# A change to a kernel

A Trainium2 kernel in raw Bass. Each change is traced through the code before it is run; then its result is given, and at the end why.

## The inputs

From the reference program:

~~~python
D_MODEL = 1024
BATCH = 1
SEQ = 256
DEPTH = 1
A_HEADS = 8
A_HEAD_DIM = 64
A_WIDTH = A_HEADS * A_HEAD_DIM
MOBA_BLOCK = 256
MOBA_TOPK = 3
MOBA_Q_CHUNK = 32
B_HEADS = 8
B_NOPE = 64
B_ROPE = 32
B_V = 64
B_WIDTH = B_HEADS * B_V
Q_LORA = 256
KV_LORA = 128
MLA_Q_BLOCK = 128
PEER_HEADS = 8
PEER_NKEYS = 128
PEER_EXPERTS = PEER_NKEYS * PEER_NKEYS
PEER_HALF = 128
PEER_QDIM = 2 * PEER_HALF
PEER_TOPK = 16
PEER_TOKEN_CHUNK = 128
ROPE_THETA = 10000.0
RMS_EPS = 1e-6
IN_WIDTHS = (A_WIDTH, A_WIDTH, A_WIDTH, Q_LORA, KV_LORA, B_ROPE, D_MODEL, D_MODEL)
IN_TOTAL = 3 * A_WIDTH + Q_LORA + KV_LORA + B_ROPE + 2 * D_MODEL
DEPTH_2 = 2
PLE_DIM = 256
N_EVEN = (DEPTH_2 + 1) // 2
N_ODD = DEPTH_2 // 2
A_WIDTH_2 = D_MODEL // 2
A_GROUPS = 4
A_GROUP_DIM = A_WIDTH_2 // A_GROUPS
A_CHUNK = 128
B_HEADS_2 = 4
B_HEAD_DIM = (D_MODEL // 2) // B_HEADS_2
B_WIDTH_2 = B_HEADS_2 * B_HEAD_DIM
B_CONV = 4
B_CHUNK = 64
C_HEADS = 8
C_HEAD_DIM = D_MODEL // (2 * C_HEADS)
Q_BLOCK = 128
def setup_inputs(seed=0):
    out = dict(first_inputs(seed))
    for name, value in second_inputs(seed + 1).items():
        if name != "x":
            out[name + "_2"] = value
    return out
def setup_inputs(seed=0):
    import zlib
    import numpy as np
    out = dict(_drawn_inputs(seed))
    spreads = {}
    factors = {'mix_norm_g': 7.725,
     'q_norm_g': 8.0,
     'kv_norm_g': 8.0,
     'ffn_norm_g': 26.08,
     'gmlp_v_gain_2': 3.643,
     'gdn_a_log_2': 3.092,
     'attn_q_gain_2': 2.991,
     'attn_k_gain_2': 3.301,
     'diff_lambda_2': 5.582,
     'ln_ple_2': 5.002}
    for name, (base, spread) in spreads.items():
        noise = np.random.default_rng([zlib.crc32(name.encode()), seed]).standard_normal(out[name].shape)
        drawn = base * np.exp(spread * noise) if base else spread * noise
        out[name] = __import__('jax').numpy.asarray(drawn.astype(out[name].dtype))
    for name, factor in factors.items():
        out[name] = (out[name] * factor).astype(out[name].dtype)
    return out
~~~

## The kernel

This version passes the check below. Parts that the changes do not touch are left out, as marked.

~~~python
from contextlib import ExitStack
import math
import numpy as np
import concourse.bass as bass
from concourse import mybir
F32 = mybir.dt.float32
F32R = mybir.dt.float32r
BF16 = mybir.dt.bfloat16
U32 = mybir.dt.uint32
I32 = mybir.dt.int32
ACT = mybir.ActivationFunctionType
ALU = mybir.AluOpType
AX_X = mybir.AxisListType.X
P = 128
SEQ, D = 256, 1024
NT = SEQ // P
# ... lines 17 to 25 left out
PE_H, NKEYS, TOPK = 8, 128, 16
# ... lines 27 to 35 left out
AHEAD = 3
# ... lines 37 to 54 left out
def chunk_plan():
    plan, first = [], {}
    def rows(name, src, blocks, c0, width):
        first[name] = len(plan)
        plan.extend((src, "row", k, c0, width) for k in blocks)
    def cols(name, src, blocks):
        first[name] = len(plan)
# ... lines 62 to 78 left out
    for layer in range(2):
# ... lines 80 to 83 left out
        first[f"mlp{layer}"] = len(plan)
        for f in range(D_FF // P + 1):
            if f < D_FF // P:
                plan.append((f"w_mlp1_{layer}", "col", f, 0, D))
# ... lines 88 to 90 left out
        rows(f"gate{layer}", f"w_gate_{layer}", range(KD), 0, D)
    return plan, first
PLAN, FIRST = chunk_plan()
GROUPS = ["qk", "vc", "ga", "gb", "qup", "kvup", "br_a", "br_b", "wout", "v", "zba", "uv", "out_e",
# ... lines 95 to 100 stand in the diff
LOOPS.update({FIRST[f"mlp{n}"] + MLP_SKIP: MLP_ROUNDS for n in range(2)})
SOLVE = [
    ("a", "kbT", "kT", -1), ("aT", "kT", "kbT", -1),
    ("N2", "N1T", "N1", 1), ("N2T", "N1", "N1T", 1),
# ... lines 105 to 122 left out
    for name, count in signals:
# ... lines 124 to 153 left out
def program(nc, ins, out):
    ctx = ExitStack()
    with ctx:
        base = -(-nc.sbuf_base // 32) * 32
        def at(name, offset, shape, dtype=F32):
            return nc.alloc_sbuf_tensor_at(name, shape, dtype, offset=base + offset)
        sems = {}
        def sem(name):
            name = SHARED.get(name, (name, 0))[0]
            if name not in sems:
                sems[name] = ctx.enter_context(nc.semaphore(name))
            return sems[name]
        def upto(name, value):
            return value + SHARED.get(name, (name, 0))[1]
        KB = 1024
        BIG, HT, MISC = 48 * KB, 176 * KB, 192 * KB
        w_raw = at("w_raw", 0, [P, RING, 1024])
        w_hi = at("w_hi", 16 * KB, [P, RING, 1024], F32R)
        w_lo = at("w_lo", 32 * KB, [P, RING, 1024], F32R)
        hT_hi = at("hT_hi", HT, [P, KD, SEQ], F32R)
        hT_lo = at("hT_lo", HT + 8 * KB, [P, KD, SEQ], F32R)
        misc_at = [MISC]
        def small(name, shape, dtype=F32):
            size = (2 if dtype == BF16 else 4) * int(np.prod(shape[1:]))
            t = at(name, misc_at[0], shape, dtype)
            misc_at[0] += -(-size // 32) * 32
            return t
        ident = small("ident", [P, P])
# ... lines 182 to 196 stand in the diff
        masks = at("masks", GT_AT, [P, 6, P])
        ones = at("ones", HOT2 + 3 * KB + KB // 2, [P, P])
        dist = at("dist", IS1, [P, 3 * P])
        ss = small("ss", [P, 2, 2])
        ms = small("ms", [P, 2])
        rstd = small("rstd", [P, 2])
        minus_half = small("minus_half", [P, 16])
        gsum = small("gsum", [P, 8])
        gvar = small("gvar", [P, 8])
        kdf = small("kdf", [P, 8])
        epsc = small("epsc", [P, 1])
        rows_f = small("rows_f", [P, N_FREQ])
        pos_i = small("pos_i", [P, 2], I32)
        pos_f = small("pos_f", [P, 2])
# ... lines 211 to 250 left out
        act_e = big("act_e", 0, [P, NKEYS, SEQ])
# ... lines 252 to 255 left out
        tk_v = big("tk_v", 105, [P, NT, 16, TOPK])
        tk_i = big("tk_i", 107, [P, NT, 16, TOPK], U32)
        tk_if = big("tk_if", 109, [P, NT, 16, TOPK])
        tk_bv = big("tk_bv", 111, [P, NT, PE_H, TOPK])
# ... lines 260 to 263 left out
        tk_sel = big("tk_sel", 118, [P, 2, NT, PE_H, TOPK])
        tk_e = big("tk_e", 96, [P, PE_H, TOPK, TOPK])
        W_hi = at("W_hi", HT, [P, 4, SEQ], F32R)
        W_lo = at("W_lo", HT + 12 * KB, [P, 4, SEQ], F32R)
# ... lines 268 to 327 left out
        x_dram = ins["x"].rearrange("(t p) d -> p t d", p=P)
        out_dram = out.rearrange("(t p) d -> p t d", p=P)
        x_spill = nc.dram_tensor("x_spill", [P, NT * D], F32).ap()
        acc = [ctx.enter_context(nc.psum_tensor(f"acc{i}", [P, 512], F32)) for i in range(4)]
# ... lines 332 to 337 stand in the diff
            if kind == "col":
                return ins[name][b]
            return ins[name][b * P:(b + 1) * P, c0:c0 + width]
        def splits_of(j):
# ... lines 342 to 355 left out
        def acc_full(eng, g, bank):
            if bank < 3:
                eng.wait_ge(sem("acc_full"), 3 * GROUPS.index(g) + bank + 1)
            else:
                used(eng, last_of[g])
        def used(eng, j, i=0):
            eng.wait_ge(sem(f"used{j % RING}"), upto(f"used{j % RING}", j // RING + i + 1))
        @block.sync
        def _(sp):
            sp.dma_start(X[:, 0, :], x_dram[:, 0, :]).then_inc(sem("x0_in"), 16)
            sp.dma_start(cols[:, :], ins["cols"]).then_inc(sem("cols_in"), 16)
            def load(j, src=None, i=0):
                s = j % RING
                use = j // RING + i
                if j >= RING:
                    sp.wait_ge(sem(f"hi{s}"), upto(f"hi{s}", use))
                    sp.wait_ge(sem(f"lo{s}"), upto(f"lo{s}", use))
                width = PLAN[j][4]
                sp.dma_start(w_raw[:, s, 0:width], src_of(j) if src is None else src).then_inc(
                    sem(f"raw{s}"), 16)
            j = 0
            while j < len(PLAN):
                if j == RING:
                    sp.dma_start(pos_i[:, :], ins["positions"]).then_inc(sem("pos_in"), 16)
                    sp.dma_start(rows_f[:, :], ins["freqs"].to_broadcast([P, N_FREQ])).then_inc(
                        sem("freq_in"), 16)
                if j == FIRST["query"] + 8:
                    sp.wait_ge(sem("ev_wout"), upto("ev_wout", 4))
# ... lines 384 to 393 stand in the diff
                        sem("rows_in"), 16)
                for layer in range(2):
                    if j == FIRST[f"ple{layer}"]:
                        mixed = "ev_out_o" if layer else "ev_out_e"
                        sp.wait_ge(sem(mixed), upto(mixed, 4))
                        sp.dma_start(p_raw[:, :, :], ins["p"][layer]).then_inc(sem("p_in"), 16)
                if j in LOOPS:
                    with sp.Fori(0, LOOPS[j]) as i:
                        for q in range(4):
                            name, kind, b = PLAN[j + q][:3]
                            n = i * (PLAN[j + 4 + q][2] - b) + b
                            src = ins[name][n] if kind == "col" else ins[name][bass.ds(n * P, P), :]
# ... lines 406 to 410 left out
            sp.wait_ge(sem("x_ple1"), upto("x_ple1", 4))
            sp.dma_start(out_dram, X[:, :, :]).then_inc(sem("stored"), 16)
            sp.wait_ge(sem("stored"), 16)
            sp.wait_ge(sem("x_spilled"), 16)
        @block.tensor
        def _(pe):
            mm = nc.tensor.matmul
# ... lines 418 to 427 stand in the diff
                            pe.wait_ge(sem(freed), upto(freed, 2 * t + n + 1))
                        mm(o, hi(t), w_hi[:, s, a:b], start=first, stop=False)
                        mm(o, hi(t), w_lo[:, s, a:b], start=False, stop=False)
                        m = mm(o, lo(t), w_hi[:, s, a:b], start=False, stop=last)
                        if last and 2 * t + n < 3:
                            m.then_inc(sem("acc_full"), 1)
                m.then_inc(sem(f"used{s}"), 1)
            def row_group(g, freed, hi=None, lo=None, blocks=None, norm=None, before=None,
                          stream=None):
                j0 = FIRST[g]
                hi = hi or (lambda k: lambda t: hT_hi[:, k, t * P:(t + 1) * P])
                lo = lo or (lambda k: lambda t: hT_lo[:, k, t * P:(t + 1) * P])
                count = last_of[g] - j0 + 1
                for k in range(count):
# ... lines 442 to 449 left out
            def col_chunk(j, i, bank, norm=None):
                s = j % RING
                chunk_in(j, i)
                wh = w_hi[:, s, :].rearrange("p (k n) -> p k n", k=KD)
                wl = w_lo[:, s, :].rearrange("p (k n) -> p k n", k=KD)
                o = col[bank][:, 0:SEQ]
                for k in range(KD):
                    if norm is not None:
                        block_in(norm, k)
                    mm(o, wh[:, k, :], hT_hi[:, k, :], start=k == 0, stop=False)
                    mm(o, wh[:, k, :], hT_lo[:, k, :], start=False, stop=False)
                    m = mm(o, wl[:, k, :], hT_hi[:, k, :], start=False, stop=k == KD - 1)
                m.then_inc(sem(f"used{s}"), 1)
# ... lines 463 to 474 left out
            def fills(name, banks, n0=0):
                for b, parts in enumerate(banks):
                    if b + n0 >= 2:
                        pe.wait_ge(sem(name + "_E"), upto(name + "_E", b + n0 - 1))
                    for c, src in parts:
                        rows_, n = src.shape[1], src.shape[0]
                        m = pe.transpose(mb[b % 2][0:rows_, c:c + n], src, ident[:, :])
                    m.then_inc(sem(name + "_T"), 1)
# ... lines 483 to 518 left out
            def scores(u):
# ... lines 520 to 523 left out
                mm(col[u % 2][:, P:3 * P], q[:, P:2 * P], k, start=True, stop=True).then_inc(
                    sem("scores"), 1)
            def causal_fills(u, probs, done, freed):
                if u >= 2:
                    pe.wait_ge(sem(freed), upto(freed, u - 1))
# ... lines 529 to 531 left out
                m.then_inc(sem(done), 1)
            def values(u, pt, v, o, done):
                mm(o(0), pt[:, 0:P], v(0), start=True, stop=True)
                mm(o(1), pt[:, P:2 * P], v(0), start=True, stop=False)
                mm(o(1), pt[:, 2 * P:3 * P], v(1), start=False, stop=True).then_inc(sem(done), 1)
# ... lines 537 to 563 left out
            pe.wait_ge(sem("merged"), 4)
# ... lines 565 to 568 left out
            for n in range(16):
                if n >= 2:
                    pe.wait_ge(sem("qp"), n - 1)
                col_chunk(FIRST["query"] + n, 0, n % 2, norm=1 if n == 0 else None)
            pe.wait_ge(sem("keys_in"), 16)
            pe.wait_ge(sem("qp"), 16)
            for t in range(NT):
                for b in range(4):
                    f = 4 * t + b
                    if f >= 2:
                        pe.wait_ge(sem("sc"), f - 1)
                    for q in range(4):
                        n = 4 * b + q
# ... lines 582 to 639 stand in the diff
                    pe.wait_ge(sem("conv"), n - 1)
                col_chunk(FIRST["qkv_e"] + n, 0, n % 2, norm=2 if n == 0 else None)
            def token_major():
                pe.wait_ge(sem("silu"), 12)
                fills("tok", [[(h * P, QKVF[:, 4 * m + h, t * P:(t + 1) * P]) for h in range(G_H)]
# ... lines 645 to 649 left out
            for t in range(NT):
                if t == 0:
                    pe.wait_ge(sem("g_ready"), upto("g_ready", 1))
                mm(mb[t][:, 0:G_H], masks[:, 2, :], stat[:, 16 + 4 * t:20 + 4 * t], start=True,
# ... lines 654 to 795 left out
            def scores1(w):
# ... lines 797 to 801 left out
                mm(col[w % 2][:, P:3 * P], q[:, P:2 * P], k, start=True, stop=True).then_inc(
# ... lines 803 to 818 left out
            for part in range(2):
                pe.wait_ge(sem("o1"), upto("o1", part + 1))
# ... lines 821 to 828 left out
        def _(act):
            f = nc.scalar.activation
            counts = {}
            def then(ins, name):
                counts[name] = counts.get(name, 0) + 1
                ins.then_inc(sem(name), 1)
                act.wait_ge(sem(name), upto(name, counts[name]))
            def split(j, i=0):
                s = j % RING
                act.wait_ge(sem(f"raw{s}"), upto(f"raw{s}", (j // RING + 1 + i) * 16))
                if j >= RING:
                    used(act, j - RING, i)
                w = PLAN[j][4] if j < len(PLAN) else D
                f(w_hi[:, s, 0:w], w_raw[:, s, 0:w], ACT.Copy).then_inc(sem(f"hi{s}"), 1)
            done = [0]
# ... lines 844 to 855 left out
            def norm_T(n, ahead=None):
                norms[0] += 1
                act.wait_ge(sem("rstd"), NT * (norms[0] + (n >= 2)))
                f(XN[:, 1, :], X[:, 1, :], ACT.Copy, scale=rstd[:, 1:2]).then_inc(sem("xn1"), 1)
                if ahead:
                    split_to(ahead)
                for k in range(KD):
                    if k % 2 == 0:
                        act.wait_ge(sem("xnT"), 4 * n + k // 2 + 1)
                    f(hT_hi[:, k, :], norm_banks[k // 2][:, (k % 2) * SEQ:(k % 2 + 1) * SEQ],
                      ACT.Copy, scale=cols[:, 8 * n + k:8 * n + k + 1]).then_inc(sem("hT_hi"), 1)
            def evacuate(g, dst, func, ev):
                for t in range(NT):
                    for n in range(2):
                        acc_full(act, g, 2 * t + n)
                        o = dst(t, n)
                        f(o, acc[2 * t + n][:, 0:o.shape[1]], func).then_inc(sem(ev), 1)
            halves = lambda m: lambda t, n: m[:, t, n * 512:(n + 1) * 512]
            def stream_hi(name, fills=range(4)):
                for b in fills:
                    act.wait_ge(sem(name + "_T"), upto(name + "_T", b + 1))
                    f(hT_hi[:, 2 * b:2 * b + 2, :].rearrange("p k s -> p (k s)"), mb[b % 2][:, :],
                      ACT.Copy).then_inc(sem(name + "_H"), 1)
# ... lines 879 to 907 left out
            for b in range(4):
                act.wait_ge(sem("qa_T"), upto("qa_T", b + 1))
                f(QTA[:, 2 * b:2 * b + 2, :].rearrange("p a s -> p (a s)"), mb[b % 2][:, :],
                  ACT.Copy).then_inc(sem("qa_E"), 1)
            for b in range(1, 8, 2):
                act.wait_ge(sem("qb_T"), upto("qb_T", b + 1))
                f(QTB[0:B_DK, 2 * b:2 * b + 2, :].rearrange("p a s -> p (a s)"), mb[1][0:B_DK, :],
                  ACT.Copy).then_inc(sem("qb_A"), 1)
            def copy_probs(u, dst, full, free, n, signal):
# ... lines 917 to 919 left out
                f(dst[:, n % 2, :], mb[n % 2][:, 0:3 * P], ACT.Copy).then_inc(sem(signal), 1)
# ... lines 921 to 937 left out
            norm(1, "ev_wout")
            norm_T(1)
            for n in range(16):
                split_to(FIRST["query"] + n + 4)
                used(act, FIRST["query"] + n)
                f(QPT[:, n, :], col[n % 2][:, 0:SEQ], ACT.Copy).then_inc(sem("qp"), 1)
            for b in range(8):
# ... lines 945 to 1002 stand in the diff
            norm(2, "ev_v")
            norm(3, "x_final")
            norm_T(2)
            for n in range(12):
# ... lines 1007 to 1010 left out
            for t in range(NT):
                acc_full(act, "zba", 2 * t)
                f(Z[:, t, :], acc[2 * t][:, :], ACT.Silu).then_inc(sem("ev_zba"), 1)
                acc_full(act, "zba", 2 * t + 1)
                f(stat[:, 8 * t:8 * t + 8], acc[2 * t + 1][:, 0:8], ACT.Copy).then_inc(
# ... lines 1016 to 1022 left out
            act.wait_ge(sem("sp"), upto("sp", 1))
            f(stat[:, 48:56], stat[:, 48:56], ACT.Exp).then_inc(sem("sp_exp"), 1)
            act.wait_ge(sem("sp"), upto("sp", 2))
# ... lines 1026 to 1036 left out
            for t in range(NT):
                acc_full(act, "uv", 2 * t)
                f(UV[:, t, 0:512], acc[2 * t][:, :], ACT.Gelu_apprx_tanh).then_inc(sem("ev_uv"), 1)
# ... lines 1040 to 1070 left out
            for n in range(1, 8, 2):
                act.wait_ge(sem("fT_T"), upto("fT_T", n + 1))
                f(fT[:, n % 4, n // 4, :, :].rearrange("p h d -> p (h d)"), mb[1][:, :],
                  ACT.Copy).then_inc(sem("fT_A"), 1)
# ... lines 1075 to 1077 left out
            for s, (result, _, _, _) in enumerate(SOLVE):
# ... lines 1079 to 1082 left out
                for t in range(NT):
                    if result in PLAIN:
                        n = NT * s + t
                        act.wait_ge(sem("sv"), n + 1)
                        f(plain[result][:, t, :, :].rearrange("p h f -> p (h f)"),
                          (acc + col)[n % 6][:, :], ACT.Copy).then_inc(sem("sv_A"), 1)
# ... lines 1089 to 1096 left out
            def mlp(layer):
                j0 = FIRST[f"mlp{layer}"]
                f0 = layer * D_FF // P
                def relu2(blk, j, i, s):
# ... lines 1101 to 1103 left out
                    f(H_r[:, s, :], col[s][:, 0:SEQ], ACT.Relu).then_inc(sem("relu"), 1)
# ... lines 1105 to 1141 left out
            def squares1(part):
                act.wait_ge(sem("pv1"), 4 * part + 4)
# ... lines 1144 to 1172 left out
        def _(pool):
            g = nc.gpsimd
            counts = {}
            def then(ins, name):
                counts[name] = counts.get(name, 0) + 1
                ins.then_inc(sem(name), 1)
                pool.wait_ge(sem(name), upto(name, counts[name]))
# ... lines 1180 to 1190 left out
            g.iota(iota_row[:, :], [[1, P]], base=0, channel_multiplier=0,
                   allow_small_or_imprecise_dtypes=True).then_inc(sem("iota"), 1)
            def rest(j, i=0):
                s = j % RING
                pool.wait_ge(sem(f"hi{s}"), upto(f"hi{s}", j // RING + 1 + i))
                if j >= RING:
                    used(pool, j - RING, i)
                w = PLAN[j][4]
# ... lines 1199 to 1206 stand in the diff
                           allow_small_or_imprecise_dtypes=True).then_inc(sem("iota"), 1)
                then(g.memset(ones[:, :], 1.0), "ones")
                def within(m, size):
                    v = masks[:, m, :].rearrange("p (b f) -> p b f", f=size)
# ... lines 1211 to 1236 left out
            def row_rstd():
                for t in range(NT):
                    r = slice(t, t + 1)
                    pool.wait_ge(sem("ss"), 4 * norms[0] + 2 * t + 2)
                    then(g.tensor_tensor(ms[:, r], ss[:, t, 0:1], ss[:, t, 1:2], ALU.add), "ms")
                    then(g.tensor_scalar(ms[:, r], ms[:, r], EPS, None, ALU.add), "ms")
                    g.tensor_tensor(rstd[:, r], ms[:, r], minus_half[:, r], ALU.pow).then_inc(
# ... lines 1244 to 1250 left out
            def delta_and_gmlp_maps():
# ... lines 1252 to 1263 left out
                for t in range(NT):
                    for m in range(M_G):
                        i = 4 * t + m
                        x = UV[:, t, 512 + m * P:512 + (m + 1) * P]
                        last = g.tensor_scalar(x, x, gsum[:, i:i + 1], gvar[:, i:i + 1], ALU.add,
# ... lines 1269 to 1324 left out
        def _(dve):
            v = nc.vector
            counts = {}
            def then(ins, name="dve"):
                counts[name] = counts.get(name, 0) + 1
                ins.then_inc(sem(name), 1)
                dve.wait_ge(sem(name), upto(name, counts[name]))
# ... lines 1332 to 1334 left out
            def over(ap, shape, axis):
                return ap.unsqueeze(axis).to_broadcast(shape)
            def hi_lo(hi, lo, src, name):
                then(v.tensor_copy(hi, src))
                then(v.tensor_tensor(lo, src, hi.bitcast(F32), ALU.subtract), name)
# ... lines 1340 to 1346 left out
            def norm_T(n, between=None):
# ... lines 1348 to 1353 left out
                for k in range(KD):
                    if k % 2 == 0:
                        dve.wait_ge(sem("hT_hi"), KD * n + k + 2)
                    v.scalar_tensor_tensor(
                        out=hT_lo[:, k, :], in0=norm_banks[k // 2][:, (k % 2) * SEQ:(k % 2 + 1) * SEQ],
                        scalar=cols[:, 8 * n + k:8 * n + k + 1], in1=hT_hi[:, k, :].bitcast(F32),
                        op0=ALU.mult, op1=ALU.subtract).then_inc(sem("hT"), 1)
            def stream_T(name, fills=range(4)):
                for b in fills:
                    dve.wait_ge(sem(name + "_H"), upto(name + "_H", b + 1))
                    k = slice(2 * b, 2 * b + 2)
                    v.tensor_tensor(hT_lo[:, k, :].rearrange("p k s -> p (k s)"), mb[b % 2][:, :],
                                    hT_hi[:, k, :].bitcast(F32).rearrange("p k s -> p (k s)"),
                                    ALU.subtract).then_inc(sem(name + "_E"), 1)
# ... lines 1368 to 1379 left out
            def residual(g, old=X):
                for t, n, a in banks(g):
                    c = slice(n * 512, (n + 1) * 512)
                    v.tensor_tensor(X[:, t, c], a[:, :], old[:, t, c], ALU.add).then_inc(
# ... lines 1384 to 1486 left out
            for t, n, a in banks("br_b"):
                c = slice(n * 512, (n + 1) * 512)
# ... lines 1489 to 1491 left out
                go(v.tensor_tensor(M[:, t, c], M[:, t, c], M2[:, t, c], ALU.add), "merged")
            stream_T("m")
            residual("wout")
            norm_T(1)
            def top16(values, index, scores, rest):
                then(v.max(values[:, 0:8], scores))
                then(v.max_index(index[:, 0:8], values[:, 0:8], scores))
# ... lines 1499 to 1514 stand in the diff
            then(v.tensor_scalar(tk_pa[:, 0], tk_bp[:, :, :, :], 4, None, ALU.logical_shift_right))
# ... lines 1516 to 1530 stand in the diff
                                         AX_X, ALU.add))
            bv = tk_bv[:, :, :, :].rearrange("p t h k -> p (t h) k")
            then(v.tensor_copy(stat[:, 0:16], bv[:, :, 0]))
            then(v.tensor_tensor(bv, bv, over(stat[:, 0:16], [P, 16, TOPK], 2), ALU.subtract),
                 "best")
            dve.wait_ge(sem("best_exp"), upto("best_exp", 1))
            then(v.tensor_reduce(stat[:, 16:32], bv, AX_X, ALU.add))
# ... lines 1538 to 1609 stand in the diff
                gated_lo(NKEYS - 2 + q, q + 2)
            dve.wait_ge(sem("x_back"), 16)
            residual("v", XB)
            dve.wait_ge(sem("rows_in"), 16)
            for t in range(NT):
                row_rstd(t)
                for h in range(2):
                    c = slice(h * 512, (h + 1) * 512)
# ... lines 1618 to 1646 left out
            then(v.tensor_scalar(u, e, 1.0, None, ALU.add), "sp")
# ... lines 1648 to 1788 left out
            def mlp(layer):
                j0 = FIRST[f"mlp{layer}"]
                f0 = layer * D_FF // P
                def squares(blk, s):
# ... lines 1793 to 1795 left out
                    v.tensor_tensor(H_lo[:, s, :], H_q[:, s, :], H_hi[:, s, :].bitcast(F32),
                                    ALU.subtract).then_inc(sem("H"), 1)
# ... lines 1798 to 1806 left out
            def gated_projection(layer, n):
                norm_T(n, between=lambda: evac(f"ple{layer}", half(G2)))
                for b in range(5):
# ... lines 1810 to 1813 left out
                    if b:
                        dve.wait_ge(sem("dve"), counts["dve"] - (b < 4))
                        t, c = (b - 1) // 2, slice(((b - 1) % 2) * 512, ((b - 1) % 2 + 1) * 512)
                        v.tensor_tensor(X[:, t, c], X[:, t, c], G2[:, t, c], ALU.add).then_inc(
# ... lines 1818 to 1823 left out
            dve.wait_ge(sem("iota"), 4)
# ... lines 1825 to 1858 left out
            def heads_out1(part):
                for t in range(NT):
                    dve.wait_ge(sem("o1_r"), upto("o1_r", NT * part + t + 1))
# ... lines 1862 to 1901 left out
def kernel(**inputs):
# ... lines 1903 to 1917 left out
    keys = np.stack([a["peer_sub_keys_1"][0], a["peer_sub_keys_2"][0]], 1)
# ... lines 1919 to 1960 left out
~~~

## The check

Each version is built for the chip and then run in the instruction-level simulator with its race detector on. The run must end, and the outputs must be finite and agree with the reference within bounds. A version can fail by a data race, a semaphore race, a deadlock, NaN or inf, wrong values, a read of memory that it has not written, or a refusal by the build. The simulator fills memory that was never written with NaN and refuses most reads of bytes that still belong to an earlier tile.

## Change 1, to the kernel above

~~~diff
--- before.py
+++ after.py
@@ -95,6 +95,9 @@
           "mlp0", "ple0", "gate0", "q1", "k1", "v1", "out_o", "mlp1", "ple1", "gate1"]
 U0, V0 = FIRST["u"], FIRST["v"]
 HALF = NKEYS // 2
+QUAD = 4
+STEPS = SEQ // QUAD
+LOOPED = HALF - 4
 MLP_SKIP = 3
 MLP_ROUNDS = (D_FF // P - 2) // 2
 LOOPS = {U0: NKEYS // 4, V0: NKEYS // 4}
@@ -182,15 +185,19 @@
         iota_row = small("iota_row", [P, P])
         cols = small("cols", [P, C_ALL])
         GT_AT = misc_at[0]
-        g_parts = small("g_parts", [P, 2, SEQ], F32R)
+        gT = small("gT", [P, SEQ])
+        small("spare", [P, SEQ])
         i1T = small("i1T", [P, SEQ], BF16)
         i2T = small("i2T", [P, SEQ], BF16)
         HOT2 = misc_at[0]
-        hot2 = small("hot2", [P, 2, 4, NKEYS], F32R)
+        hot2 = small("hot2", [P, 2, 4, NKEYS])
         IS1 = misc_at[0]
-        is1 = small("is1", [P, 4, HALF])
-        hot1 = small("hot1", [P, 2, 4, 2, HALF], F32R)
-        g4 = small("g4", [P, 4, HALF])
+        small("spare1", [P, SEQ])
+        HOT1 = misc_at[0]
+        hot1 = small("hot1", [P, 2, 4, NKEYS])
+        small("spare2", [P, SEQ])
+        W0_hi = at("W0_hi", HOT2, [P, 2, SEQ], F32R)
+        W0_lo = at("W0_lo", HOT1, [P, 2, SEQ], F32R)
         causal = at("causal", GT_AT, [P, 3 * P])
         causal1 = at("causal1", HOT2 + 2 * KB, [P, 3 * P])
         WST = at("WST", HOT2, [P, M_G, P])
@@ -332,6 +339,11 @@
         col = [ctx.enter_context(nc.psum_tensor(f"col{i}", [P, 512], F32)) for i in range(2)]
         mb = [ctx.enter_context(nc.psum_tensor(f"mb{i}", [P, 512], F32)) for i in range(2)]
         norm_banks = [col[0], col[1], mb[0], mb[1]]
+        iota_ps = acc[0][:, 0:P]
+        first_ps = acc[0][:, P:P + SEQ]
+        index_ps = acc[1]
+        is_ps = acc[1]
+        gelu_ps = [acc[2], acc[3]]
         block = ctx.enter_context(nc.Block())
         def src_of(j):
             name, kind, b, c0, width = PLAN[j]
@@ -384,10 +396,10 @@
                     sp.dma_start(x_spill, X[:, :, :]).then_inc(sem("x_spilled"), 16)
                     sp.dma_start(KST[:, :, :], ins["sub_keys"]).then_inc(sem("keys_in"), 16)
                 if j == FIRST["qkv_e"]:
-                    used(sp, V0 - 1)
+                    used(sp, V0 + 1)
                     sp.wait_ge(sem("x_spilled"), 16)
                     sp.dma_start(XB[:, :, :], x_spill).then_inc(sem("x_back"), 16)
-                    sp.wait_ge(sem("gate"), NKEYS)
+                    sp.wait_ge(sem("gate"), STEPS)
                     sp.dma_start(WST[:, :, :], ins["gmlp_w"]).then_inc(sem("wst_in"), 16)
                     sp.wait_ge(sem("W_lo"), ROWS_OVER)
                     sp.dma_start(rows[:, :], ins["rows"].to_broadcast([P, R_ALL])).then_inc(
@@ -418,10 +430,12 @@
             def chunk_in(j, i=0):
                 pe.wait_ge(sem(f"hi{j % RING}"), upto(f"hi{j % RING}", j // RING + i + 1))
                 pe.wait_ge(sem(f"lo{j % RING}"), upto(f"lo{j % RING}", j // RING + i + 1))
-            def row_chunk(j, i, hi, lo, first, last, freed=None):
+            def row_chunk(j, i, hi, lo, first, last, freed=None, second_half=None):
                 s = j % RING
                 chunk_in(j, i)
                 for t in range(NT):
+                    if t and second_half:
+                        second_half()
                     for n, (a, b) in enumerate(splits_of(j)):
                         o = acc[2 * t + n][:, 0:b - a]
                         if first and freed:
@@ -582,58 +596,52 @@
                         m = mm(mb[f % 2][:, q * P:(q + 1) * P], QPT[:, n, t * P:(t + 1) * P],
                                KST[:, n, :], start=True, stop=True)
                     m.then_inc(sem("scT"), 1)
-            def u_round(r):
-                for q in range(4):
-                    n = r * 4 + q
-                    if not (isinstance(n, int) and n < 2):
-                        pe.wait_ge(sem("gelu"), n - 1)
-                    col_chunk(U0 + q, r, q % 2)
-                    yield q
-            def gates(n, q):
-                pe.wait_ge(sem("hot"), n + 1)
+            def u_chunk(q, r):
+                n = r * 4 + q
                 if not (isinstance(n, int) and n < 2):
-                    pe.wait_ge(sem("gated"), n - 1)
-                for t in range(4):
-                    m = mm(mb[q % 2][:, t * P:(t + 1) * P], hot2[:, q % 2, t, :],
-                           hot1[:, q % 2, t, :, :].rearrange("p a c -> p (a c)"), start=True,
-                           stop=True)
+                    pe.wait_ge(sem("gelu"), n - 1)
+                col_chunk(U0 + q, r, q % 2)
+            def gates(s):
+                pe.wait_ge(sem("hot"), s + 1)
+                if s >= 2:
+                    pe.wait_ge(sem("gated"), s - 1)
+                for t in range(QUAD):
+                    m = mm(mb[s % 2][:, t * P:(t + 1) * P], hot2[:, s % 2, t, :],
+                           hot1[:, s % 2, t, :], start=True, stop=True)
                 m.then_inc(sem("gate"), 1)
             def v_round(r, first=False, last=False):
                 for q in range(4):
                     n = r * 4 + q
+                    hi, lo = (W0_hi, W0_lo) if first and q < 2 else (W_hi, W_lo)
                     pe.wait_ge(sem("W_hi"), n + 1)
                     pe.wait_ge(sem("W_lo"), n + 1)
-                    row_chunk(V0 + q, r, lambda t: W_hi[:, q, t * P:(t + 1) * P],
-                              lambda t: W_lo[:, q, t * P:(t + 1) * P],
-                              first and q == 0, last and q == 3)
-                    yield q
-            QUARTER = HALF // 4
-            for _ in u_round(0):
-                pass
-            with pe.Fori(1, QUARTER) as r:
-                for _ in u_round(r):
-                    pass
-            pe.wait_ge(sem("sc"), 8)
-            pe.wait_ge(sem("picks"), upto("picks", 1))
-            pick_maps = [tk_bv[:, :, :, :], tk_sel[:, 0, :, :, :], tk_sel[:, 1, :, :, :]]
-            fills("pk", [[((m % 2) * SEQ + t * P, pick_maps[m][:, t].rearrange("p h k -> p (h k)"))
-                          for m in ms for t in range(NT)] for ms in ((0, 1), (2,))])
+                    row_chunk(V0 + q, r, lambda t: hi[:, q, t * P:(t + 1) * P],
+                              lambda t: lo[:, q, t * P:(t + 1) * P],
+                              first and q == 0, last and q == 3,
+                              second_half=(lambda: pe.wait_ge(sem("merged"), STEPS))
+                              if first and q == 0 else None)
+            for q in range(4):
+                u_chunk(q, 0)
+            with pe.Fori(1, LOOPED // 4) as r:
+                for q in range(4):
+                    u_chunk(q, r)
+            for n in range(LOOPED, HALF):
+                if n == HALF - 2:
+                    pe.wait_ge(sem("sc"), 8)
+                    pe.wait_ge(sem("picks"), upto("picks", 1))
+                    pick_maps = [tk_bv[:, :, :, :], tk_sel[:, 0, :, :, :], tk_sel[:, 1, :, :, :]]
+                    fills("pk", [[((m % 2) * SEQ + t * P,
+                                   pick_maps[m][:, t].rearrange("p h k -> p (h k)"))
+                                  for m in ms for t in range(NT)] for ms in ((0, 1), (2,))])
+                u_chunk(n % 4, n // 4)
             pe.wait_ge(sem("pk_E"), upto("pk_E", 2))
-            for q in u_round(QUARTER):
-                gates(q, q)
-            with pe.Fori(QUARTER + 1, 2 * QUARTER) as r:
-                for q in u_round(r):
-                    gates((r - QUARTER) * 4 + q, q)
-            for q in v_round(0, first=True):
-                gates(HALF + q, q)
-            with pe.Fori(1, QUARTER) as r:
-                for q in v_round(r):
-                    gates(r * 4 + q + HALF, q)
-            with pe.Fori(QUARTER, 2 * QUARTER - 1) as r:
-                for _ in v_round(r):
-                    pass
-            for _ in v_round(2 * QUARTER - 1, last=True):
-                pass
+            for s in range(STEPS):
+                gates(s)
+                u_chunk(s % 4, (HALF + s) // 4)
+            v_round(0, first=True)
+            with pe.Fori(1, NKEYS // 4 - 1) as r:
+                v_round(r)
+            v_round(NKEYS // 4 - 1, last=True)
             norm_T(2)
             for n in range(12):
                 if n >= 2:
@@ -945,58 +953,52 @@
                 act.wait_ge(sem("scT"), b + 1)
                 f(SC[:, b // 4, 4 * (b % 4):4 * (b % 4) + 4, :].rearrange("p a n -> p (a n)"),
                   mb[b % 2][:, :], ACT.Copy).then_inc(sem("sc"), 1)
-            def gates_of(q):
-                return mb[q % 2][:, :].rearrange("p (t a c) -> p t a c", t=4, a=2)
-            def gate_rest(n, q):
-                act.wait_ge(sem("gate"), n + 1)
-                if not (isinstance(n, int) and n == 0):
-                    act.wait_ge(sem("gated"), n)
-                f(g4[:, :, :], gates_of(q)[:, :, 1, :], ACT.Copy).then_inc(sem("gate_rest"), 1)
-            def u_round(r, gates_from=None):
+            def u_chunk(q, r):
+                split(U0 + q + AHEAD, r)
+                used(act, U0 + q, r)
+                f(act_e[:, r * 4 + q, :], col[q % 2][:, 0:SEQ], ACT.Gelu).then_inc(sem("gelu"), 1)
+            def u_chunk_gated(s):
+                n, known = HALF + s, QUAD * (s + 1)
+                split(U0 + n + AHEAD)
+                used(act, U0 + n)
+                if s >= 2:
+                    act.wait_ge(sem("merged"), s - 1)
+                x = f(gelu_ps[s % 2][:, 0:known], col[n % 2][:, 0:known], ACT.Gelu)
+                if known < SEQ:
+                    x = f(act_e[:, n, known:SEQ], col[n % 2][:, known:SEQ], ACT.Gelu)
+                x.then_inc(sem("gelu"), 1)
+            assert done[0] == U0 + AHEAD
+            with act.Fori(0, LOOPED // 4 - 1) as r:
                 for q in range(4):
-                    split(U0 + q + AHEAD, r)
-                    used(act, U0 + q, r)
-                    f(act_e[:, r * 4 + q, :], col[q % 2][:, 0:SEQ], ACT.Gelu).then_inc(
-                        sem("gelu"), 1)
-                    if gates_from is not None:
-                        gate_rest(r * 4 + q - gates_from, q)
-            assert done[0] == U0 + AHEAD
-            with act.Fori(0, HALF // 4 - 2) as r:
-                u_round(r)
+                    u_chunk(q, r)
             act.wait_ge(sem("best"), upto("best", 1))
             f(tk_bv[:, :, :, :], tk_bv[:, :, :, :], ACT.Exp).then_inc(sem("best_exp"), 1)
-            with act.Fori(HALF // 4 - 2, HALF // 4) as r:
-                u_round(r)
+            for n in range(LOOPED - 4, HALF):
+                u_chunk(n % 4, n // 4)
             act.wait_ge(sem("x_spilled"), 16)
             act.wait_ge(sem("pk_E"), upto("pk_E", 2))
-            u_round(HALF // 4, HALF)
-            with act.Fori(HALF // 4 + 1, NKEYS // 4) as r:
-                u_round(r, HALF)
+            for s in range(STEPS - 1):
+                u_chunk_gated(s)
+            def first_hi(q):
+                f(W0_hi[:, q, :], act_e[:, q, :], ACT.Copy).then_inc(sem("W_hi"), 1)
+            act.wait_ge(sem("gated"), STEPS)
+            first_hi(0)
+            first_hi(1)
+            u_chunk_gated(STEPS - 1)
             def gated_hi(r, q):
                 c = 4 * r + q % 4 if q < 4 else 4 * (r + 1) + q % 4
                 q, n = q % 4, r if q < 4 else r + 1
                 if not (isinstance(c, int) and c < 4):
                     used(act, V0 + q, n - 1)
                 f(W_hi[:, q, :], act_e[:, c, :], ACT.Copy).then_inc(sem("W_hi"), 1)
-            def v_round(r, count=4, rests=False):
+            def v_round(r, count=4):
                 for q in range(4):
                     split(V0 + q + AHEAD, r)
                     if q < count:
                         gated_hi(r, q + 2)
-                    if rests:
-                        gate_rest(r * 4 + q + HALF, q)
-            act.wait_ge(sem("gated"), HALF)
-            used(act, V0 - 1)
-            gated_hi(0, 0)
-            gated_hi(0, 1)
-            v_round(0, rests=True)
-            with act.Fori(1, HALF // 4 - 1) as r:
-                v_round(r, rests=True)
-            v_round(HALF // 4 - 1, count=2, rests=True)
-            act.wait_ge(sem("gated"), NKEYS)
-            gated_hi(HALF // 4, 0)
-            gated_hi(HALF // 4, 1)
-            with act.Fori(HALF // 4, NKEYS // 4 - 1) as r:
+            act.wait_ge(sem("merged"), STEPS)
+            v_round(0)
+            with act.Fori(1, NKEYS // 4 - 1) as r:
                 v_round(r)
             v_round(NKEYS // 4 - 1, count=2)
             done[0] = FIRST["qkv_e"] + AHEAD
@@ -1199,8 +1201,8 @@
                 g.tensor_tensor(w_lo[:, s, 0:w], w_raw[:, s, 0:w], w_hi[:, s, 0:w].bitcast(F32),
                                 ALU.subtract).then_inc(sem(f"lo{s}"), 1)
             def block_masks():
-                pool.wait_ge(sem("gate"), NKEYS)
-                pool.wait_ge(sem("hot"), NKEYS)
+                pool.wait_ge(sem("gate"), STEPS)
+                used(pool, V0 + 1)
                 causal_mask(causal1)
                 for c, base in ((0, 0), (1, P), (2, 0)):
                     g.iota(dist[:, c * P:(c + 1) * P], [[-1, P]], base=base, channel_multiplier=1,
@@ -1499,16 +1501,24 @@
                 then(v.match_replace(rest, values[:, 0:8], scores, LOWEST))
                 then(v.max(values[:, 8:16], rest))
                 then(v.max_index(index[:, 8:16], values[:, 8:16], rest))
+            dve.wait_ge(sem("ev_wout"), upto("ev_wout", 4))
+            dve.wait_ge(sem("iota"), 1)
+            then(v.tensor_copy(iota_ps, iota_row[:, :]))
             for t in range(NT):
                 for n in range(16):
                     if n % 4 == 0:
                         dve.wait_ge(sem("sc"), 4 * t + n // 4 + 1)
                     top16(tk_v[:, t, n, :], tk_i[:, t, n, :], SC[:, t, n, :], tk_s2[:, 0:NKEYS])
-            then(v.tensor_copy(tk_if[:, :, :, :], tk_i[:, :, :, :]))
+            index = index_ps[:, :].rearrange("p (t n a) -> p t n a", t=NT, n=16)
+            first = first_ps.rearrange("p (t h a) -> p t h a", t=NT, h=PE_H)
+            then(v.tensor_copy(index, tk_i[:, :, :, :]))
+            for t in range(NT):
+                then(v.tensor_copy(first[:, t], tk_v[:, t, :, :].rearrange(
+                    "p (h m) a -> p m h a", m=2)[:, 0]))
             for t in range(NT):
                 for h in range(PE_H):
                     then(v.tensor_tensor(tk_c[:, :].rearrange("p (a b) -> p a b", a=TOPK),
-                                         over(tk_v[:, t, 2 * h, :], [P, TOPK, TOPK], 2),
+                                         over(first[:, t, h, :], [P, TOPK, TOPK], 2),
                                          over(tk_v[:, t, 2 * h + 1, :], [P, TOPK, TOPK], 1),
                                          ALU.add))
                     top16(tk_bv[:, t, h, :], tk_bp[:, t, h, :], tk_c[:, :], tk_s2[:, :])
@@ -1516,15 +1526,14 @@
             then(v.tensor_scalar(tk_pa[:, 1], tk_bp[:, :, :, :], 15, None, ALU.bitwise_and))
             then(v.tensor_copy(tk_pf[:, :, :, :, :].rearrange("p m t h k -> p (m t h k)"),
                                tk_pa[:, :, :, :, :].rearrange("p m t h k -> p (m t h k)")))
-            dve.wait_ge(sem("iota"), 1)
             for m in range(2):
                 for t in range(NT):
-                    ix = tk_if[:, t, :, :].rearrange("p (h m) a -> p m h a", m=2)[:, m]
+                    ix = index[:, t, :, :].rearrange("p (h m) a -> p m h a", m=2)[:, m]
                     e = tk_e[:, :, :, :].rearrange("p h k a -> p (h k) a")
                     then(v.tensor_tensor(
                         e, over(tk_pf[:, m, t, :, :].rearrange("p h k -> p (h k)"),
                                 [P, PE_H * TOPK, TOPK], 2),
-                        over(iota_row[:, 0:TOPK], [P, PE_H * TOPK, TOPK], 1), ALU.is_equal))
+                        over(iota_ps[:, 0:TOPK], [P, PE_H * TOPK, TOPK], 1), ALU.is_equal))
                     then(v.tensor_tensor(tk_e[:, :, :, :], tk_e[:, :, :, :],
                                          over(ix, [P, PE_H, TOPK, TOPK], 2), ALU.mult))
                     then(v.tensor_reduce(tk_sel[:, m, t, :, :].rearrange("p h k -> p (h k)"), e,
@@ -1538,72 +1547,57 @@
             then(v.reciprocal(stat[:, 16:32], stat[:, 16:32]))
             then(v.tensor_tensor(bv, bv, over(stat[:, 16:32], [P, 16, TOPK], 2), ALU.mult), "picks")
             dve.wait_ge(sem("pk_T"), upto("pk_T", 1))
-            hi_lo(g_parts[:, 0, :], g_parts[:, 1, :], mb[0][:, 0:SEQ], "dve")
+            then(v.tensor_copy(gT[:, :], mb[0][:, 0:SEQ]))
             then(v.tensor_copy(i1T[:, :], mb[0][:, SEQ:2 * SEQ]), "pk_E")
             dve.wait_ge(sem("pk_T"), upto("pk_T", 2))
             then(v.tensor_copy(i2T[:, :], mb[1][:, 0:SEQ]), "pk_E")
-            def hot(n, n_half, q, part):
-                if not (isinstance(n, int) and n < 2):
-                    dve.wait_ge(sem("gate"), n - 1)
-                tok = bass.ds(n_half * 4, 4)
-                v.tensor_tensor(hot2[:, q % 2, :, :], over(iota_row[:, :], [P, 4, NKEYS], 1),
-                                over(i2T[:, tok], [P, 4, NKEYS], 2), ALU.is_equal).then_inc(
-                    sem("hot2"), 1)
-                if not (isinstance(n, int) and n == 0):
-                    dve.wait_ge(sem("hot"), n)
-                v.tensor_tensor(is1[:, :, :], over(iota_row[:, part * HALF:(part + 1) * HALF],
-                                                   [P, 4, HALF], 1),
-                                over(i1T[:, tok], [P, 4, HALF], 2), ALU.is_equal).then_inc(
-                    sem("hot1"), 1)
-                dve.wait_ge(sem("hot1"), n + 1)
-                v.tensor_tensor(
-                    hot1[:, q % 2, :, :, :], is1[:, :, :].unsqueeze(2).to_broadcast([P, 4, 2, HALF]),
-                    g_parts[:, :, tok].bitcast(F32).rearrange("p a t -> p t a").unsqueeze(3)
-                    .to_broadcast([P, 4, 2, HALF]), ALU.mult).then_inc(sem("hot"), 1)
-            def apply_gates(n, n_half, q, part):
-                dve.wait_ge(sem("gate_rest"), n + 1)
-                v.tensor_tensor(g4[:, :, :], mb[q % 2][:, :].rearrange(
-                    "p (t a c) -> p t a c", t=4, a=2)[:, :, 0, :], g4[:, :, :], ALU.add).then_inc(
-                    sem("gate_sum"), 1)
-                dve.wait_ge(sem("gate_sum"), n + 1)
-                e = act_e[:, part * HALF:(part + 1) * HALF, bass.ds(n_half * 4, 4)]
-                v.tensor_tensor(e, g4[:, :, :].rearrange("p t c -> p c t"), e,
-                                ALU.mult).then_inc(sem("gated"), 1)
-            def gated_lo(c, q):
+            def hot(s):
+                if s >= 2:
+                    dve.wait_ge(sem("gate"), s - 1)
+                tok = slice(QUAD * s, QUAD * s + QUAD)
+                keys = over(iota_ps, [P, QUAD, NKEYS], 1)
+                is1 = is_ps[:, :].rearrange("p (t c) -> p t c", t=QUAD)
+                v.tensor_tensor(is1, keys, over(i1T[:, tok], [P, QUAD, NKEYS], 2),
+                                ALU.is_equal).then_inc(sem("hot1"), 1)
+                v.tensor_tensor(hot2[:, s % 2, :, :], keys, over(i2T[:, tok], [P, QUAD, NKEYS], 2),
+                                ALU.is_equal).then_inc(sem("hot2"), 1)
+                dve.wait_ge(sem("hot1"), s + 1)
+                v.tensor_tensor(hot1[:, s % 2, :, :], is1, over(gT[:, tok], [P, QUAD, NKEYS], 2),
+                                ALU.mult).then_inc(sem("hot"), 1)
+                dve.wait_ge(sem("hot"), s + 1)
+            def apply_gates(s):
+                dve.wait_ge(sem("gate"), s + 1)
+                known = HALF + s
+                tok = slice(QUAD * s, QUAD * s + QUAD)
+                gate = mb[s % 2][:, :].rearrange("p (t c) -> p c t", t=QUAD)
+                v.tensor_copy(act_e[:, known:NKEYS, tok], gate[:, known:NKEYS, :]).then_inc(
+                    sem("gate_kept"), 1)
+                e = act_e[:, 0:known, tok]
+                v.tensor_tensor(e, gate[:, 0:known, :], e, ALU.mult).then_inc(sem("gated"), 1)
+            def merge(s):
+                dve.wait_ge(sem("gelu"), HALF + s + 1)
+                dve.wait_ge(sem("gate_kept"), s + 1)
+                dve.wait_ge(sem("gated"), s + 1)
+                e = act_e[:, HALF + s, 0:QUAD * (s + 1)]
+                v.tensor_tensor(e, gelu_ps[s % 2][:, 0:QUAD * (s + 1)], e, ALU.mult).then_inc(
+                    sem("merged"), 1)
+            def gated_lo(c, q, hi=W_hi, lo=W_lo):
                 dve.wait_ge(sem("W_hi"), c + 1)
-                v.tensor_tensor(W_lo[:, q, :], act_e[:, c, :],
-                                W_hi[:, q, :].bitcast(F32), ALU.subtract).then_inc(
-                    sem("W_lo"), 1)
-            ROUNDS = HALF // 4
-            hot(0, 0, 0, 0)
-            hot(1, 1, 1, 0)
+                v.tensor_tensor(lo[:, q, :], act_e[:, c, :], hi[:, q, :].bitcast(F32),
+                                ALU.subtract).then_inc(sem("W_lo"), 1)
+            hot(0)
+            hot(1)
+            dve.wait_ge(sem("x_spilled"), 16)
             dve.wait_ge(sem("gelu"), HALF)
-            with dve.Fori(0, ROUNDS - 1) as r:
-                for q in range(4):
-                    apply_gates(r * 4 + q, r * 4 + q, q, 0)
-                    hot(r * 4 + q + 2, r * 4 + q + 2, q, 0)
-            for q in range(4):
-                n = HALF - 4 + q
-                apply_gates(n, n, q, 0)
-                hot(n + 2, (n + 2) % HALF, q, (n + 2) // HALF)
-            dve.wait_ge(sem("gelu"), NKEYS)
-            gated_lo(0, 0)
-            gated_lo(1, 1)
-            with dve.Fori(0, ROUNDS - 1) as r:
-                for q in range(4):
-                    gated_lo(r * 4 + q + 2, (q + 2) % 4)
-                    apply_gates(r * 4 + q + HALF, r * 4 + q, q, 1)
-                    hot(r * 4 + q + HALF + 2, r * 4 + q + 2, q, 1)
-            for q in range(4):
-                n = HALF - 4 + q
-                if q < 2:
-                    gated_lo(n + 2, q + 2)
-                apply_gates(n + HALF, n, q, 1)
-                if q < 2:
-                    hot(n + HALF + 2, n + 2, q, 1)
-            gated_lo(HALF, 0)
-            gated_lo(HALF + 1, 1)
-            with dve.Fori(ROUNDS, 2 * ROUNDS - 1) as r:
+            for s in range(STEPS):
+                apply_gates(s)
+                if s + 2 < STEPS:
+                    hot(s + 2)
+                if s == STEPS - 1:
+                    gated_lo(0, 0, W0_hi, W0_lo)
+                    gated_lo(1, 1, W0_hi, W0_lo)
+                merge(s)
+            with dve.Fori(0, NKEYS // 4 - 1) as r:
                 for q in range(4):
                     gated_lo(r * 4 + q + 2, (q + 2) % 4)
             for q in range(2):
~~~

### Trace

1. Hunks in diff order:
 - Constants: QUAD=4, STEPS=64, LOOPED=60.
 - Small buffers: `gT`, `spare*`, and F32 `hot2`/`hot1` replace `g_parts`, `is1`, `g4`. `W0_hi` lies at HOT2, `W0_lo` at HOT1.
 - PSUM aliases: `iota_ps` and `first_ps` in acc[0], `index_ps` and `is_ps` in acc[1], `gelu_ps` in acc[2] and acc[3].
 - SP: waits `used(V0+1)` and `gate` ≥ 64.
 - PE: `row_chunk` gains `second_half`; the U, gate and V loops are rewritten.
 - ACT: `u_chunk`, `u_chunk_gated`, `first_hi`, `v_round`.
 - Pool: `block_masks` waits change.
 - DVE: top-k operands move to PSUM; `hot`, `apply_gates`, `merge` and `gated_lo` are rewritten, with semaphores `gate_kept` and `merged`.

2. Layout. `gT`+`spare` = 1024+1024 bytes, equal to the old `g_parts` 2048. `hot2` stays at 2·4·128·4 = 4096. `spare1` is 1024 like `is1`, `hot1` is 4096 as before, and `spare2` is 1024 like `g4`. Nothing later moves. `W0_hi` is 2·256·4 = 2048 bytes, exactly slot 0 of `hot2`; `W0_lo` is slot 0 of `hot1`.

3. PSUM sizes. acc[0] holds 128+256 = 384 words, acc[1] holds 2·16·16 = 512 (index) or 4·128 = 512 (is), and each `gelu_ps` holds at most 256. All fit a 512-word bank.

4. Operand rules. The Trainium skill (PSUM page) allows a VectorE instruction one tensor input from PSUM and only 4-byte writes. `is1` takes `iota_ps` (PSUM) and `i1T` (SBUF); the product takes `is1` (PSUM) and `gT`; the candidate add takes `first` and `tk_v`; `merge` takes `gelu_ps` and `act_e`. Each has one PSUM input, and all PSUM outputs are F32. Legal.

5. Are acc[0] and acc[1] free at the iota copy? `dve.wait_ge(sem("ev_wout"), upto("ev_wout", 4))` follows the four residual reads of acc, and `iota` ≥ 1 covers `iota_row`. That closes it.

6. Trip counts. PE runs U chunks 0..3, then `Fori(1, 15)` for 4..59, then 60..63 with the pick fills at 62, then 64+s. ACT runs `Fori(0, 14)` for 0..55, the Exp, 56..63, then s=0..62 and 63. Splits reach U0+127+3 = V0+2, and `v_round` starts at V0+3. `W_hi` totals 2 + 4 + 120 + 2 = 128; `W_lo` totals 2 + 124 + 2 = 128. Counts agree.

7. Gate slots. `hot(s)` waits `gate` ≥ s-1 before reusing slot s%2. `gates(s)` waits `hot` ≥ s+1 and `gated` ≥ s-1, so apply(s-2) has read mb[s%2]. `hot(s)` ends with `dve.wait_ge(sem("hot"), s + 1)`, so rewriting `is_ps` is ordered too.

8. Gate algebra. At s=0, tokens 0..3 multiply chunks 0..63 and their gates are stored in chunks 64..127. ACT chunk 64 writes tokens 4..255 to `act_e` and tokens 0..3 to `gelu_ps[0]`; merge(0) multiplies tokens 0..3. At s=1, chunks 0..64 are multiplied, chunk 64 being known through merge(0)'s `gelu` ≥ 65. At s=63, chunk 127 goes wholly to `gelu_ps[1]`. The scheme is right if every wait holds.

9. The upper half of `act_e` covers the `tk_*` buffers and possibly X. apply(0) follows `pk_T` ≥ 2 and `x_spilled`, so the printed readers have finished.

10. The two-slot `gelu_ps` rests on `act.wait_ge(sem("merged"), s - 1)`. Is `merged` a fresh counter? It is not. The unchanged kernel has `go(v.tensor_tensor(M[:, t, c], M[:, t, c], M2[:, t, c], ALU.add), "merged")`, once for each of four banks, and PE executes `pe.wait_ge(sem("merged"), 4)` before the wout stage. The body of `go` is left out, but that PE wait shows the four increments exist. The new lines use `sem("merged")` with raw values and no offset of 4. No printed line clears it, and a SHARED mapping would not remove the four earlier counts.

11. By hand: `merged` is 4 when the gate phase starts; merge(0) makes it 5. At s=2, ACT asks for ≥ 1, already true, then writes `gelu_ps[0][:, 0:12]` in acc[2]. merge(0) reads acc[2] columns 0..3. In general the wait for s-1 covers only merge(s-6), not merge(s-2).

12. Does another chain order merge(0) before ACT's s=2 write? ACT needs `used(U0+66)`. PE issues that chunk after gates(2), which needs `hot` ≥ 3 and `gated` ≥ 1. On DVE the order is apply(0), hot(2), merge(0), so both are met before merge(0). U chunk 66 also needs `gelu` ≥ 65, from ACT itself. For a middle s=30, gates(30) needs hot(30), which follows merge(27) only; merge(28) stays open. The write to acc[2+s%2] is unordered with the read by merge(s-2), in the same columns as well as the same bank.

13. Last trip. PE's `second_half` waits `merged` ≥ 64, met by merge(59). `W_lo` ≥ 1 adds merge(62), because gated_lo(0) comes after it. merge(63)'s read of acc[3] is not ordered before PE's t=1, n=1 write there. ACT's Gelu write of acc[3] at s=63 is also unordered with that PE write. A second race.

14. Remaining places. W0 slots: ACT waits `gated` ≥ 64, which implies `gate` ≥ 64, so gates(62) and gates(63) have read the hot buffers. `WST` and `dist` overlay W0 only after `used(V0+1)`. Pool cannot hang there if it passed the old `gate` ≥ 128, which came deep in the V rounds. W_hi writes over hT follow `used(act, U0+127)`. No cycle appears: DVE s needs PE gates(s) and ACT s, and neither waits on a later DVE step.

15. Weighing. The stale base of `merged` leaves ACT's PSUM write unordered with DVE's read from s=2 on every schedule. Corrupted products would be a consequence, possible only on some timings. The waits are weaker rather than unreachable, so no hang arises, and all increments of `merged` come from DVE in order, so no semaphore race. The forecast is a data race on acc[2]/acc[3].

Verdict before the run: it fails with a data race (chance of passing: 5 in 100).

### Result

The version failed with a data race.

~~~text
PsumBankConflict: PSUM bank conflict (core 0): Activation WRITE(acc2) and the earlier DVE READ(acc2) both use PSUM bank 2, partitions 0-31, and nothing orders them: the earlier instruction is DVE instruction #492 and engine Activation is only synchronized with DVE instructions through #491.
Prior Instruction I-11497 : DVE TensorTensor wait:S[gated]>=1 out=[dt.float32@act_e_120_set+16384:[[32768, 128], [1, 4]]] in=[dt.float32@acc2_set:[[512, 128], [1, 4]], dt.float32@act_e_120_set+16384:[[32768, 128], [1, 4]]] op=AluOpType.mult  update:S[merged]++1
Current Instruction I-8313 : ACT Activation wait:S[merged]>=1 out=[dt.float32@acc2_set:[[512, 128], [1, 12]]] in=[dt.float32@col0_set:[[512, 128], [1, 12]], 0, 1, 0] func=ActivationFunctionType.Gelu 
~~~

## Trying a fix

Steps 10, 11 and 13 found it: M's four `merged` increments make ACT's `merged` >= 1 true before DVE #492 reads acc2. The three gate-phase waits need counts starting at zero; a separate semaphore supplies them without assuming how left-out lines use `merged`.

~~~diff
--- before.py
+++ after.py
@@ -619,5 +619,5 @@
                               lambda t: lo[:, q, t * P:(t + 1) * P],
                               first and q == 0, last and q == 3,
-                              second_half=(lambda: pe.wait_ge(sem("merged"), STEPS))
+                              second_half=(lambda: pe.wait_ge(sem("gelu_merged"), STEPS))
                               if first and q == 0 else None)
             for q in range(4):
@@ -963,5 +963,5 @@
                 used(act, U0 + n)
                 if s >= 2:
-                    act.wait_ge(sem("merged"), s - 1)
+                    act.wait_ge(sem("gelu_merged"), s - 1)
                 x = f(gelu_ps[s % 2][:, 0:known], col[n % 2][:, 0:known], ACT.Gelu)
                 if known < SEQ:
@@ -997,5 +997,5 @@
                     if q < count:
                         gated_hi(r, q + 2)
-            act.wait_ge(sem("merged"), STEPS)
+            act.wait_ge(sem("gelu_merged"), STEPS)
             v_round(0)
             with act.Fori(1, NKEYS // 4 - 1) as r:
@@ -1581,5 +1581,5 @@
                 e = act_e[:, HALF + s, 0:QUAD * (s + 1)]
                 v.tensor_tensor(e, gelu_ps[s % 2][:, 0:QUAD * (s + 1)], e, ALU.mult).then_inc(
-                    sem("merged"), 1)
+                    sem("gelu_merged"), 1)
             def gated_lo(c, q, hi=W_hi, lo=W_lo):
                 dve.wait_ge(sem("W_hi"), c + 1)
~~~

ACT's wait for s-1 now covers merge(s-2), and PE's wait for 64 covers merge(63) before acc[2] and acc[3] are rewritten. DVE needs no later ACT step to reach merge(s-2), so no cycle arises. One more semaphore is created, but `gate_rest` and `gate_sum` are gone and only `gate_kept` was added. The remaining risk is a second fault that the early stop hid, in the buffer overlays or the V rounds. Chance of passing: 85 in 100.

The patched version passed the check.

The check reported no race with the new name; the patched version was not run on a chip. The patch cures the fault: `gelu_merged` starts at zero, so all three waits count only the `merge` calls. It keeps the whole change and gives up only the overlap that was the race. The wait for 64 covers step 13's acc[3] race too, though no run tested that hunk alone.

## Why change 1 failed

The deciding rule comes from the code: a wait on a cumulative count must include the increments made earlier under the same name. Before the change ACT's Gelu wrote `act_e`, not acc[2] or acc[3], and the printed lines use `merged` only for the `M` halves and PE's wait for 4.

A chip would be exposed too. The Trainium skill's PSUM page says a ScalarE write and a VectorE read of one bank and quadrant at once raise `PSUM_COLLISION`, with wrong data. Whether they overlap in time on a chip was not run.

The trace in hindsight. Step 10 decided it, by finding `merged` already incremented four times; steps 11 and 12 gave the exact pair and showed why the path through the hot buffers stops before the merge. Recounted, these hold: `merged` ≥ s-1 proves only `merge(s-6)`; 64 is reached at `merge(59)`; `W_hi` and `W_lo` each total 128. The message shows the wait on `merged` built with the raw count, as step 10 read it. Step 13's second race, on acc[3], was never reported by a run; the patched version does not have it, since `gelu_merged` ≥ 64 needs `merge(63)`, which follows the last Gelu. Step 5 rested partly on left-out lines for the `ev_wout` increments, and step 9 on unprinted buffer positions.

To carry over. When a change adds increments or raw-count waits on a named semaphore, search the whole kernel for earlier users of that name and add their counts before trusting a threshold such as `s - 1`.
